# A change to a kernel

A Trainium2 kernel in raw Bass. Each change is traced through the code before it is run; then its result is given, and at the end why.

## The inputs

From the reference program:

~~~python
D_MODEL = 1024
BATCH = 1
SEQ = 1024
DEPTH = 1
DEC_BATCH = 8
DEC_SEQ = 4
PAST_LEN = 2048
PAGE_SIZE = 128
NORM_EPS = 1e-6
GDN_HEADS = 8
GDN_DK = 128
GDN_DV = 128
GDN_CONV = 4
GDN_CHUNK = 64
GDN_QK_WIDTH = GDN_HEADS * GDN_DK
GDN_WIDTH = GDN_HEADS * GDN_DV
GDN_CONV_DIM = 2 * GDN_QK_WIDTH + GDN_WIDTH
SWA_Q_HEADS = 16
SWA_KV_HEADS = 4
SWA_HEAD_DIM = 64
SWA_GROUP = SWA_Q_HEADS // SWA_KV_HEADS
SWA_WIDTH = SWA_Q_HEADS * SWA_HEAD_DIM
SWA_KV_WIDTH = SWA_KV_HEADS * SWA_HEAD_DIM
WINDOW = 128
IN_SIZES = (GDN_QK_WIDTH, GDN_QK_WIDTH, GDN_WIDTH, GDN_WIDTH, GDN_HEADS, GDN_HEADS, SWA_WIDTH, SWA_KV_WIDTH, SWA_KV_WIDTH, D_MODEL, D_MODEL)
IN_DIM = sum(IN_SIZES)
N_GROUPS = 4
EXPERTS_PER_GROUP = 8
N_EXPERTS = N_GROUPS * EXPERTS_PER_GROUP
TOP_K = 2
EXPERT_FF = 512
MOE_BLOCK = 128
kernel_name = 'hybrid_gdn_swa_sink_hmoe_step'
~~~

The reference program's inputs, by name, type and shape:

~~~text
x_prompt: float32 [1, 1024, 1024]
x_sample: float32 [8, 4, 1024]
state_gdn: float32 [1, 8, 8, 128, 128]
state_conv: float32 [1, 8, 3, 3072]
cache_k_win: float32 [1, 8, 128, 4, 64]
cache_v_win: float32 [1, 8, 128, 4, 64]
c_prompt: float32 [1, 1024]
c_sample: float32 [8, 1024]
w_ada: float32 [1, 1024, 6144]
b_ada: float32 [1, 6144]
g_mix_pre: float32 [1, 1024]
g_mix_post: float32 [1, 1024]
g_ffn_pre: float32 [1, 1024]
g_ffn_post: float32 [1, 1024]
w_in: float32 [1, 1024, 7696]
conv_w: float32 [1, 4, 3072]
a_log: float32 [1, 8]
dt_bias: float32 [1, 8]
gdn_norm: float32 [1, 128]
sinks: float32 [1, 16]
w_br_gdn: float32 [1, 1024, 1024]
w_br_swa: float32 [1, 1024, 1024]
w_out: float32 [1, 1024, 1024]
w_group: float32 [1, 1024, 4]
b_group: float32 [1, 4]
w_router: float32 [1, 1024, 32]
b_router: float32 [1, 32]
w_gate: float32 [1, 32, 1024, 512]
w_up: float32 [1, 32, 1024, 512]
w_down: float32 [1, 32, 512, 1024]
~~~

## The kernel

This version passes the check below. Parts that the changes do not touch are left out, as marked.

~~~python
from contextlib import ExitStack
import concourse.bass as bass
from concourse import mybir
ACT = mybir.ActivationFunctionType
ALU = mybir.AluOpType
AX_X = mybir.AxisListType.X
F32 = mybir.dt.float32
F32R = mybir.dt.float32r
I32 = mybir.dt.int32
U32 = mybir.dt.uint32
P = 128
D = 1024
KD = D // P
T = 1024
NB, TS = 8, 4
NS = NB * TS
NT = T // P
TA = T + NS
H, DK = 8, 128
CONV = 4
QH, KVH, DH = 16, 4, 64
GQ = QH // KVH
WIN = 128
NG, EG = 4, 8
NE = NG * EG
FF = 512
# ... lines 27 to 48 left out
    def sb(self, name, shape, dt=F32):
        return self.ctx.enter_context(self.nc.sbuf_tensor(name, shape, dt))
# ... lines 51 to 53 left out
        at = -(-self.nc.sbuf_base // 32) * 32
# ... lines 55 to 58 left out
    def sem(self, name):
        return self.ctx.enter_context(self.nc.semaphore(name))
def constants(nc, c, pool):
    steps = []
    def ones(ap):
# ... lines 64 to 66 left out
    def select(ap, op, fill, base, pattern, channel):
        steps.append(lambda: nc.gpsimd.affine_select(out=ap, in_=ap, compare_op=op, fill=fill, base=base,
                                                     pattern=pattern, channel_multiplier=channel))
# ... lines 70 to 98 left out
    for n, step in enumerate(steps):
# ... lines 100 to 102 left out
def front(nc, c, x_prompt, x_sample, c_prompt, c_sample, w_ada, b_ada, g_pre, w_in, a_log, dt_bias, conv_w, state_conv):
    R = 1 + NB
# ... lines 105 to 114 left out
    with ExitStack() as ctx:
# ... lines 116 to 119 left out
        brow, two = k.sb("ada_bias", [1, 6 * D]), k.sb("ada_two", [1, R])
# ... lines 121 to 132 left out
        B = [k.psum(f"fr_b{n}") for n in range(8)]
# ... lines 134 to 144 left out
        va, vb, vv, vp = k.sem("ab_act"), k.sem("ab_act2"), k.sem("ab_dve"), k.sem("ab_pe")
        src = kmajor(w_ada[0])
        xT = lambda n: B[4 + n // 2][:, (n % 2) * TG:(n % 2 + 1) * TG]
        with nc.Block() as block:
            @block.sync
            def _(sp):
                def load(n):
                    g, kk = divmod(n, KD)
                    sp.dma_start(w[n % RING][:], src[:, kk, g * GC:(g + 1) * GC]).then_inc(w_loaded[n % RING], 16)
# ... lines 154 to 278 left out
                def step(ins):
                    n[0] += 1
                    ins.then_inc(vv, 1)
                    dve.wait_ge(vv, n[0])
# ... lines 283 to 374 left out
def delta_prompt(nc, c, w_in, gdn_norm, out_state):
# ... lines 376 to 382 left out
    with ExitStack() as ctx:
# ... lines 384 to 386 left out
        hh, hl = c.hh, c.hT_r
# ... lines 388 to 394 left out
        gn = k.sb("gd_gn", [P, 1])
        S = k.sb("gd_S", [P, P])
        vn = k.sb("gd_vn", [P, P])
        grp = lambda n: [k.sb(f"gd_{n}{g}", [P, C4]) for g in range(2)]
        E, DT, qd, qkm, AT, Y, YT, T1, k2, kdt, vt = (grp(n) for n in (
            "E", "DT", "qd", "qkm", "AT", "Y", "YT", "T1", "k2", "kdt", "vt"))
        nwT = k2
# ... lines 402 to 408 left out
        pv = k.psum("gd_pv")
        sem = k.sem
# ... lines 411 to 414 left out
        halo, staged, qk_taps, qk_proj, qk_evac, v_proj, v_evac, z_proj, z_evac = (sem("gd_" + n) for n in (
# ... lines 416 to 425 left out
        wt, nw, s_zero, vps, vns, sps, ss, o_sq, o_sum, o_log, o_root, o_gate, o_done, stored = (sem("gd_" + n) for n in (
# ... lines 427 to 445 left out
        with nc.Block() as block:
# ... lines 447 to 453 left out
            def _(sp):
                def load(t, j):
                    sp.dma_start(w[t][:], wsrc[:, :, bass.ds(j * P + (CQ, CK, CV, CZ)[t], P)]).then_inc(w_loaded[t], 16)
# ... lines 457 to 494 left out
            def _(pool):
# ... lines 496 to 519 left out
                nc.gpsimd.affine_select(out=Ib[:], in_=Ib[:], compare_op=ALU.not_equal, fill=1.0, base=0, pattern=[[1, BS], [-1, BS]],
                                        channel_multiplier=0).then_inc(eyes, 1)
# ... lines 522 to 525 left out
            def _(act):
# ... lines 527 to 564 left out
                def body(i, nxt):
# ... lines 566 to 572 left out
                    for t in range(2):
                        for g in range(2):
                            n = i * 4 + t * 2 + g + 1
                            act.wait_ge(summed, n)
                            nc.scalar.activation(th[t][:, g * C4:(g + 1) * C4], X[g][t][:], ACT.Ln,
                                                 scale=float(DK) if t == 0 else 1.0, bias=c.bias[:, 2 - t:3 - t]).then_inc(logged, 1)
# ... lines 579 to 679 left out
                    def step(ins, n):
                        ins.then_inc(solving, 1)
                        dve.wait_ge(solving, i * STEPS + (n + 1))
# ... lines 683 to 784 left out
            def _(pe):
# ... lines 786 to 830 left out
                def body(i, nxt):
                    pe.wait_ge(z_evac, i * 3 + 3)
                    pe.wait_ge(staged, i * 2 + 1)
# ... lines 834 to 842 left out
                    for t in range(2):
                        pe.wait_ge(squared, i * 2 + t + 1)
                        for g in range(2):
                            nc.tensor.matmul(X[g][t][:], c.ones[:], th[t][:, g * C4:(g + 1) * C4], start=True, stop=True).then_inc(summed, 1)
# ... lines 847 to 871 left out
                    for l in (4, 5, 6):
# ... lines 873 to 897 left out
                        for g in range(2):
# ... lines 899 to 901 left out
                            if l < 6:
                                quad(X[g][0], YT[g], T1[g]).then_inc(p2, 1)
# ... lines 904 to 910 left out
                    for g in range(2):
# ... lines 912 to 914 left out
                        quad(pp[g], k2[g], YT[g]).then_inc(wt, 1)
# ... lines 916 to 920 left out
                    for ch in range(NT):
# ... lines 922 to 927 left out
                        nc.tensor.matmul(pv[:, 0:P], nwT[g][:, at], S[:], start=False, stop=True).then_inc(vps, 1)
# ... lines 929 to 931 left out
                        pe.wait_ge(vns, i * 8 + ch + 1)
                        nc.tensor.matmul(X[g][0][:, at], vn[:], qkm[g][:, at], start=False, stop=True)
                        nc.tensor.matmul(pps[:, 0:P], kdt[g][:, at], vn[:], start=True, stop=True).then_inc(sps, 1)
# ... lines 935 to 937 left out
                    for g in range(2):
                        pe.wait_ge(o_sq, i * 2 + g + 1)
                        nc.tensor.matmul(X[g][1][:], c.ones[:], T1[g][:], start=True, stop=True).then_inc(o_sum, 1)
                pe.wait_ge(w_low, 1)
                for n in range(KD):
                    pe.wait_ge(h_low, n + 1)
                    for u in range(3):
                        for v, (a, b) in enumerate(passes(0, n, slice(u * C3, (u + 1) * C3))):
                            last = nc.tensor.matmul((pps, pv, pp[0])[u][:, 0:C3], a, b, start=(n == 0 and v == 0), stop=(n == KD - 1 and v == 2))
                        if n == KD - 1:
                            last.then_inc(qk_proj, 1)
                for t in (1, 3):
                    for u in range(3):
                        for half in range(2):
                            project(t, u, half, 0)
                heads(body)(pe)
def delta_sample(nc, c, w_in, gdn_norm, state_gdn, out_state, out_conv_p, out_conv_s):
    HS = H * NS
    with ExitStack() as ctx:
        k = Kit(nc, ctx)
        y = k.sb("ds_y", [P, 3 * H, NB, TS])
        tmp = k.sb("ds_tmp", [P, 3 * H, NB, TS])
        sq = k.sb("ds_sq", [P, 2 * HS])
# ... lines 961 to 969 stand in the diff
        kt, k2, vt = (tok3[:, n * H * P:(n + 1) * H * P] for n in range(3))
        kdt = kt
        RC = NB * (CONV - 1)
        strip = k.sb("co_strip", [P, 3 * H, NB, CONV - 1])
        strip_p = k.sb("co_strip_p", [P, CONV - 1, 3 * H])
# ... lines 975 to 992 stand in the diff
        wv, wv_r = k.sb_reused("ds_wv", [P, KD, KV])
# ... lines 994 to 1006 stand in the diff
                def load(h):
                    sp.dma_start(S[h % WAYS][:], state_gdn[0, :, h].rearrange("s k v -> k s v")).then_inc(s_loaded[h % WAYS], 16)
                sp.dma_start(wv[:], kmajor(w_in[0])[:, :, CVB:CVB + KV]).then_inc(wv_loaded, 16)
                for h in range(WAYS):
                    load(h)
                sp.dma_start(gn[:], gdn_norm.rearrange("a d -> d a")).then_inc(gn_loaded, 16)
                sp.dma_start(c.wk[:], kmajor(w_in[0])[:, :, CKB:CKB + P]).then_inc(wk_loaded, 16)
                for a in range(2):
                    for t in range(2):
                        at = CQB + (a * GQ + t) * DH
                        sp.dma_start(c.wq[:, :, t * P + a * DH:t * P + (a + 1) * DH], kmajor(w_in[0])[:, :, at:at + DH]).then_inc(wk_loaded, 16)
# ... lines 1018 to 1033 stand in the diff
                n = [0]
                def step(ins):
                    n[0] += 1
                    ins.then_inc(pools, 1)
                    pool.wait_ge(pools, n[0])
                nc.gpsimd.tensor_copy(strip_p[:], c.preP[:].rearrange("p s h j -> p j (s h)")).then_inc(packed, 1)
                nc.gpsimd.tensor_copy(strip[:], c.preS[:, :, :, TS:TS + CONV - 1]).then_inc(packed, 1)
# ... lines 1041 to 1068 stand in the diff
                    act.wait_ge(v_mul, n + 1)
                    src, dst = (B[VB[n]][:, 0:KV], c.vtok[:, n + 1, :]) if n < NT else (B[VB[n]][0:NS, 0:KV], c.vS[:])
                    nc.scalar.activation(dst, src, ACT.Copy).then_inc(v_out, 1)
                for m in range(4):
                    act.wait_ge(co_turned, m + 1)
                    nc.scalar.activation(rows_s[:, m * 512:(m + 1) * 512], B[m][0:RC, :], ACT.Copy).then_inc(co_out, 1)
                act.wait_ge(wv_loaded, 16)
# ... lines 1076 to 1081 left out
                act.wait_ge(vec, 7)
                nc.scalar.activation(tmp[:], y[:], ACT.Tanh, scale=0.5).then_inc(act_s, 1)
                nc.scalar.activation(zt[:], c.zS[:], ACT.Tanh, scale=0.5).then_inc(act_s, 1)
                nc.scalar.preload_act_table_set('natural_log_exp_and_others')
                act.wait_ge(vec, 8)
                nc.scalar.activation(sq[:], yf[:, 0:2 * HS], ACT.Square).then_inc(act_s, 1)
                act.wait_ge(pes, 1)
                nc.scalar.activation(sq[:, 0:HS], B[0][:, 0:HS], ACT.Ln, scale=float(DK), bias=c.bias[:, 2:3])
                nc.scalar.activation(sq[:, HS:2 * HS], B[0][:, HS:2 * HS], ACT.Ln, bias=c.bias[:, 1:2]).then_inc(act_s, 1)
                act.wait_ge(act_s, 4)
                nc.scalar.activation(sq[:], sq[:], ACT.Exp, scale=-0.5).then_inc(act_s, 1)
                act.wait_ge(pes, 2)
                nc.scalar.activation(EG[:], B[1][:, 0:HS], ACT.Exp).then_inc(act_s, 1)
                act.wait_ge(vec, 12)
                nc.scalar.activation(DT[:], E[:], ACT.Exp).then_inc(act_s, 1)
                for n in range(4):
# ... lines 1098 to 1116 stand in the diff
            def _(dve):
                n = [0]
                def step(ins):
                    n[0] += 1
                    ins.then_inc(vec, 1)
                    dve.wait_ge(vec, n[0])
                taps = c.taps[:].rearrange("p s h j -> p (s h) j")
                tap = lambda j: taps[:, :, j:j + 1].unsqueeze(3).to_broadcast([P, 3 * H, NB, TS])
                step(nc.vector.tensor_tensor(y[:], c.preS[:, :, :, 0:TS], tap(0), ALU.mult))
                for j in range(1, CONV):
                    step(nc.vector.tensor_tensor(tmp[:], c.preS[:, :, :, j:j + TS], tap(j), ALU.mult))
                    step(nc.vector.tensor_tensor(y[:], y[:], tmp[:], ALU.add))
                dve.wait_ge(act_s, 1)
                step(nc.vector.scalar_tensor_tensor(yf, tmp[:].rearrange("p n b r -> p (n b r)"), 1.0, yf, ALU.add, ALU.mult))
                dve.wait_ge(act_s, 2)
                step(nc.vector.scalar_tensor_tensor(zt[:], zt[:], 1.0, c.zS[:], ALU.add, ALU.mult))
                dve.wait_ge(act_s, 5)
                step(nc.vector.tensor_tensor(yf[:, 0:2 * HS], yf[:, 0:2 * HS], sq[:], ALU.mult))
# ... lines 1135 to 1141 stand in the diff
                step(nc.vector.tensor_tensor(AT[:], B[2][0:NS, 0:HS], DT[:], ALU.mult))
                step(nc.vector.tensor_tensor(h3(AT[:]), h3(AT[:]), par(c.beta).to_broadcast([NS, H, NS]), ALU.mult))
                step(nc.vector.tensor_tensor(qkm[:], B[3][0:NS, 0:HS], DT[:], ALU.mult))
                step(nc.vector.tensor_tensor(h3(a0[:]), h3(AT[:]), m8(c.levels[:, 0]), ALU.mult))
                step(nc.vector.tensor_tensor(h3(a1[:]), h3(AT[:]), m8(c.levels[:, 1]), ALU.mult))
                step(nc.vector.tensor_tensor(h3(YT[:]), m8(c.ident[:]), h3(a0[:]), ALU.subtract))
                dve.wait_ge(kvT, 1)
                dve.wait_ge(co_stored, 32)
                for m in range(2):
                    at = slice(m * 512, (m + 1) * 512)
                    step(nc.vector.tensor_copy(kt[:, at], B[4 + m][0:NS, :]))
                    step(nc.vector.tensor_scalar(vt[:, at], B[6 + m][0:NS, :], 0.5, None, ALU.mult))
                step(nc.vector.tensor_tensor(h3(k2), h3(kt), par(c.eg).to_broadcast([NS, H, P]), ALU.mult))
                step(nc.vector.tensor_tensor(h3(kdt), h3(kt), par(c.kd).to_broadcast([NS, H, P]), ALU.mult))
                dve.wait_ge(pes, 5)
# ... lines 1157 to 1183 stand in the diff
            def _(pe):
                def heads(f):
                    for h in range(H):
                        last = f(h, slice(h * NS, (h + 1) * NS))
                    last.then_inc(pes, 1)
                q = lambda h: yf[:, h * NS:(h + 1) * NS]
                kk = lambda h: yf[:, HS + h * NS:HS + (h + 1) * NS]
                def strips(m):
                    for n in range(4 * m, 4 * m + 4):
                        last = nc.tensor.transpose(B[m % 4][0:RC, (n % 4) * P:(n % 4 + 1) * P], strip[:, n].rearrange("p b j -> p (b j)"), c.ident[:])
                    last.then_inc(co_turned, 1)
                def values(t):
                    at, dst = (slice(t * P, (t + 1) * P), B[VB[t]][:, 0:KV]) if t < NT else (slice(T, TA), B[VB[t]][0:NS, 0:KV])
                    for n in range(KD):
                        for v, (a, x) in enumerate(((c.hh, wvh), (c.hT_r, wvh), (c.hh, wv_r))):
                            last = nc.tensor.matmul(dst, a[:, n, at], x[:, n, :], start=(n == 0 and v == 0), stop=(n == KD - 1 and v == 2))
                    last.then_inc(v_mul, 1)
# ... lines 1201 to 1207 left out
                nc.tensor.transpose(B[2][0:3 * H * (CONV - 1), 0:P], strip_p[:].rearrange("p j n -> p (j n)"), c.ident[:]).then_inc(co_turned, 1)
                pe.wait_ge(co_out, 7)
                pe.wait_ge(act_s, 3)
                nc.tensor.matmul(B[0][:], c.ones[:], sq[:], start=True, stop=True).then_inc(pes, 1)
# ... lines 1212 to 1214 left out
                pe.wait_ge(vec, 10)
                heads(lambda h, at: nc.tensor.matmul(B[2][0:NS, at], kk(h), kk(h), start=True, stop=True))
                heads(lambda h, at: nc.tensor.matmul(B[3][0:NS, at], kk(h), q(h), start=True, stop=True))
                pe.wait_ge(v_out, 1)
                for s in range(2):
                    for h in range(H):
                        at = (s + 1) * HS + h * NS
                        last = nc.tensor.transpose(B[4 + 2 * s + h // 4][0:NS, (h % 4) * P:(h % 4 + 1) * P], yf[:, at:at + NS], c.ident[:])
                last.then_inc(kvT, 1)
                values(1)
                pe.wait_ge(act_s, 6)
                pe.wait_ge(vec, 12)
                values(2)
                pe.wait_ge(vec, 20)
                heads(lambda h, at: nc.tensor.matmul(B[2][0:NS, at], a0[:, at], c.ident[0:NS, 0:NS], start=True, stop=True))
                pe.wait_ge(v_out, 2)
# ... lines 1231 to 1270 stand in the diff
    C3 = TA // 3
    ITS, PAIRS = KVH, KVH // 2
    NBLOCKS = ITS * NT
    with ExitStack() as ctx:
        k = Kit(nc, ctx)
        wq1, wq1_r = k.sb_reused("wp_wq1", [P, KD, 2 * P])
        wq, wq_r = (c.wq, wq1), (c.wq_r, wq1_r)
        wqh = (c.wqh, k.sb("wp_wqh1", [P, KD, 2 * P], F32R))
        wk, wk_r, wkh = c.wk, c.wk_r, c.wkh
        qT = k.sb("wp_qT", [P, 2, T])
        kT = k.sb("wp_kT", [P, WIN + T])
        mask = k.sb("wp_mask", [P, 2, W2])
# ... lines 1283 to 1288 left out
        pv, pj = k.psum("wp_values"), k.psum("wp_proj_psum")
# ... lines 1290 to 1322 left out
        with nc.Block() as block:
            @block.sync
            def _(sp):
                def load_q(i):
                    for a in range(2):
                        at = CQB + ((i // 2) * 2 + a) * GQ * DH + (i % 2) * 2 * DH
                        for t in range(2):
                            sp.dma_start(wq[i % 2][:, :, t * P + a * DH:t * P + (a + 1) * DH], src[:, :, at + t * DH:at + (t + 1) * DH]).then_inc(q_loaded[i % 2], 16)
                def load_k(pr):
                    sp.dma_start(wk[:], src[:, :, CKB + pr * P:CKB + (pr + 1) * P]).then_inc(k_loaded, 16)
# ... lines 1333 to 1335 left out
                for n, cache in ((8, cache_k), (9, cache_v)):
                    sp.dma_start(outs[n][0, :, 0:WIN - TS].rearrange("b w h d -> b w (h d)"), cache[0, :, TS:WIN].rearrange("b w h d -> b w (h d)")).then_inc(old, 16)
                sp.dma_start(outs[5][0, 0].rearrange("w h d -> w (h d)"), c.vtok[:, NT, :]).then_inc(stored, 16)
                for s_ in range(NB):
                    sp.dma_start(outs[9][0, s_, WIN - TS:WIN].rearrange("w h d -> w (h d)"), c.vS[s_ * TS:(s_ + 1) * TS, :]).then_inc(stored, 16)
# ... lines 1341 to 1348 left out
                for s_ in range(NB):
                    sp.dma_start(outs[8][0, s_, WIN - TS:WIN].rearrange("w h d -> w (h d)"), ks[s_ * TS:(s_ + 1) * TS, :]).then_inc(stored, 16)
# ... lines 1351 to 1354 left out
            def _(pool):
# ... lines 1356 to 1361 left out
                for ap, base, pattern, channel in ((mask[:], 0, [[0, 2], [1, W2]], -1), (mask[:], WIN, [[0, 2], [-1, W2]], 1)):
                    n += 1
                    nc.gpsimd.affine_select(out=ap, in_=ap, compare_op=ALU.is_ge, fill=NEG, base=base, pattern=pattern, channel_multiplier=channel).then_inc(made, 1)
                    pool.wait_ge(made, n)
                nc.gpsimd.memset(mask[:, 0, 0:WIN], NEG).then_inc(made, 1)
# ... lines 1367 to 1369 left out
                pool.dma_start(c.yb[NE * P:NSLOT].rearrange("(b p) d -> p b d", p=P), zero[:].unsqueeze(1).to_broadcast([P, NOV, D])).then_inc(padded, 16)
                for n in range(NBLOCKS):
                    pool.wait_ge(recip, n + 1)
                    nc.gpsimd.tensor_tensor(s[n % 3][:], s[n % 3][:], rd[n % 2][:].unsqueeze(2).to_broadcast([P, GQ, W2]), ALU.mult).then_inc(normed, 1)
                pool.wait_ge(padded, 32)
            @block.scalar
            def _(act):
                def high_q(i):
                    act.wait_ge(q_loaded[i % 2], 64 * ((i + 1) // 2))
                    nc.scalar.activation(wqh[i % 2][:], wq[i % 2][:], ACT.Copy).then_inc(q_high, 1)
                def high_k(pr):
                    act.wait_ge(k_loaded, 16 * pr)
                    nc.scalar.activation(wkh[:], wk[:], ACT.Copy).then_inc(k_high, 1)
# ... lines 1383 to 1427 left out
            def _(dve):
                def low_q(i):
                    dve.wait_ge(q_high, i)
                    nc.vector.tensor_tensor(wq_r[i % 2][:], wq[i % 2][:], wqh[i % 2][:].bitcast(F32), ALU.subtract).then_inc(q_low, 1)
                def low_k(pr):
                    dve.wait_ge(k_high, pr)
                    nc.vector.tensor_tensor(wk_r[:], wk[:], wkh[:].bitcast(F32), ALU.subtract).then_inc(k_low, 1)
# ... lines 1435 to 1439 left out
                def outcopy(n):
                    i, q = divmod(n, NT)
                    dve.wait_ge(pvs, n + 1)
                    nc.vector.tensor_copy(c.obT[:, 2 * i:2 * i + 2, q * P:(q + 1) * P], pv[:, 0:2 * P].rearrange("p (t q) -> p t q", t=2)).then_inc(outs_, 1)
# ... lines 1444 to 1448 left out
                for n in range(NBLOCKS + 3):
                    i, q = divmod(n, NT)
                    b = n % 2
                    if n < NBLOCKS:
# ... lines 1453 to 1455 left out
                        for m in range(2):
                            nc.vector.scalar_tensor_tensor(s[n % 3][:].rearrange("p (t a) k -> p a t k", a=2)[:, m], sc[b][m][:].rearrange("p (g k) -> p g k", g=2), SCALE,
                                                           mask[:, min(q, 1), :].unsqueeze(1).to_broadcast([P, 2, W2]), ALU.mult, ALU.add).then_inc(masked, 1)
# ... lines 1459 to 1482 left out
            def _(pe):
# ... lines 1484 to 1508 left out
                def scores(n):
# ... lines 1510 to 1513 left out
                    for g in range(GQ):
                        half = slice(g % 2 * DH, (g % 2 + 1) * DH)
# ... lines 1516 to 1527 left out
                def values(n):
                    i, q = divmod(n, NT)
                    pe.wait_ge(t_act, n + 1)
                    pe.wait_ge(t_dve, n + 1)
                    if n >= 1:
                        pe.wait_ge(outs_, n)
                    for par in range(2):
                        h = (i // 2) * 2 + par
                        for m in range(2):
                            last = nc.tensor.matmul(pv[par * DH:(par + 1) * DH, 0:2 * P], c.vtok[:, q + m, h * DH:(h + 1) * DH],
                                                    pt[n % 2][m][:].rearrange("p (t a q) -> p t a q", t=2, a=2)[:, :, par, :], start=(m == 0), stop=(m == 1))
                    last.then_inc(pvs, 1)
# ... lines 1540 to 1553 left out
def window_sample(nc, c, w_in, cache_v, sinks):
    KV = KVH * DH
    NK = WIN + NS
# ... lines 1557 to 1559 left out
    with ExitStack() as ctx:
# ... lines 1561 to 1570 left out
        mask = k.sb("ws_mask", [P, NK])
# ... lines 1572 to 1574 left out
        B = [k.psum(f"ws_b{n}") for n in range(8)]
        v_loaded, sk_loaded, oa_loaded, rest_loaded = (k.sem("ws_" + n) for n in ("v_loaded", "sk_loaded", "oa_loaded", "oa_rest_loaded"))
        pools, vec, spread, kts, scored, turned, valued, exped, pts, oa_out = (k.sem("ws_" + n) for n in (
            "pool", "dve", "spread", "k_turned", "scored", "turned", "values", "exp", "pt", "oa_out"))
        kt_out = [k.sem(f"ws_kt_out{b}") for b in range(2)]
        with nc.Block() as block:
# ... lines 1581 to 1594 left out
                def step(ins):
                    n[0] += 1
                    ins.then_inc(pools, 1)
                    pool.wait_ge(pools, n[0])
# ... lines 1599 to 1611 left out
            def _(pe):
# ... lines 1613 to 1623 left out
                for pr in range(2):
                    for a in range(2):
                        half = slice(a * DH, (a + 1) * DH)
                        nc.tensor.matmul(B[6 + a][:, pr * NK + WIN:(pr + 1) * NK], qn[half, pr].rearrange("p x r -> p (x r)"), c.kS[half, pr, :], start=True, stop=True)
                for y in range(NB // 2):
                    pe.wait_ge(kt_out[y % 2], y // 2 + 1)
                    for pr in range(2):
                        for w in range(2):
                            for a in range(2):
                                half = slice(a * DH, (a + 1) * DH)
# ... lines 1634 to 1679 left out
                def step(ins):
                    n[0] += 1
                    ins.then_inc(vec, 1)
                    dve.wait_ge(vec, n[0])
# ... lines 1684 to 1718 left out
def merge(nc, c, w_in, w_br_gdn, w_br_swa):
    G = 3
    R = TA // G
    FT = D // P
    STEPS = G * FT
    with ExitStack() as ctx:
# ... lines 1725 to 1753 left out
        with nc.Block() as block:
            @block.sync
            def _(sp):
                def load(q, at):
                    if q == 3:
                        for a in range(2):
                            for pr in range(KVH // 2):
                                sp.dma_start(wl[3][a * DH:(a + 1) * DH, pr * GQ:(pr + 1) * GQ, :], swa[a, pr, :, :, bass.ds(at, P)]).then_inc(w_loaded[3], 16)
                        return
                    src, c0 = sources[q]
                    sp.dma_start(wl[q][:], src[:, :, bass.ds(at + c0, P)]).then_inc(w_loaded[q], 16)
# ... lines 1765 to 1832 left out
            def _(dve):
# ... lines 1834 to 1839 left out
                def half(q, s, b):
                    dve.wait_ge(tanhed, s * 2 + (q + 1))
                    dve.wait_ge(mul, s * 4 + (q + 3))
                    dve.wait_ge(added, s)
                    nc.vector.scalar_tensor_tensor((ma, mb)[q][b][:], (ta, tb)[q][b][:], 1.0, pm[b][2 + q][:, 0:R], ALU.add, ALU.mult).then_inc(halved, 1)
# ... lines 1845 to 1866 left out
def out_project(nc, c, x_prompt, x_sample, w_out, g_post, g_pre, w_group, b_group, w_router, b_router):
    NL = NG + NE
    with ExitStack() as ctx:
# ... lines 1870 to 1874 left out
        gate, scale, shift = (k.sb("op_" + n, [P, 2, D]) for n in ("gate", "scale", "shift"))
# ... lines 1876 to 2051 left out
def route(nc, c, w_gate, w_up, w_down):
    NT1 = NT + 1
    L = c.logits
    with ExitStack() as ctx:
# ... lines 2056 to 2059 left out
        E = k.sb("rt_E", [P, NT1, NE])
        m1, m2, best = k.sb("rt_m1", [P, NT1]), k.sb("rt_m2", [P, NT1]), k.sb("rt_best", [P, NT1])
        M = [k.sb(f"rt_M{n}", [P, NT1, NE]) for n in range(2)]
        both, pre = k.sb("rt_both", [P, NT1, NE]), k.sb("rt_pre", [P, NT1, NE])
# ... lines 2064 to 2076 left out
        made, vec, exped, ranked, counted, overs, placed = (k.sem("rt_" + n) for n in (
# ... lines 2078 to 2080 left out
        with nc.Block() as block:
# ... lines 2082 to 2104 left out
            def _(pe):
                pe.wait_ge(vec, 35)
                flat = lambda ap: ap.rearrange("p t e -> p (t e)")
# ... lines 2108 to 2120 left out
            def _(dve):
                v = nc.vector
                def step(ins):
                    steps[0] += 1
                    ins.then_inc(vec, 1)
                    dve.wait_ge(vec, steps[0])
# ... lines 2127 to 2193 left out
                for m in range(2):
                    half = slice(m * NT1, (m + 1) * NT1)
# ... lines 2196 to 2208 left out
def experts(nc, c, w_gate, w_up, w_down):
    with ExitStack() as ctx:
# ... lines 2211 to 2219 left out
        th, two, gu = (k.sb("ex_" + n, [P, FF]) for n in ("th", "two", "gu"))
# ... lines 2221 to 2244 left out
        with nc.Block() as block:
            @block.sync
            def _(sp):
                def load(e, b, u):
                    sp.dma_start(unit_tile(wl[b][u], u), expert_unit(w_gate, w_up, w_down, u, e)).then_inc(w_loaded[b][u], 16)
# ... lines 2250 to 2428 left out
def overflow_experts(nc, c, g_post, w_gate, w_up, w_down):
    with ExitStack() as ctx:
# ... lines 2431 to 2436 left out
        th, two, gu, actT = (k.sb("ov_" + n, [P, FF]) for n in ("th", "two", "gu", "actT"))
# ... lines 2438 to 2533 left out
def combine(nc, c, y_prompt, y_sample):
    WAYS = 4
# ... lines 2536 to 2662 left out
    c.ident, c.ones, c.upper, c.before = (k.sb(n, [P, P]) for n in ("ident", "ones", "upper", "before"))
    c.seq_ones, c.seq_upper = k.sb("seq_ones", [NS, NS]), k.sb("seq_upper", [NS, NS])
    c.levels = k.sb("levels", [P, 7, P])
    c.bias = k.sb("bias", [P, 5])
# ... lines 2667 to 2670 left out
    at = (TOP - EARLY - 12544) // 32 * 32
# ... lines 2672 to 2679 left out
    c.wk = nc.alloc_sbuf_tensor_at("wp_wk", [P, KD, P], F32, offset=at)
    c.wk_r = nc.alloc_sbuf_tensor_at("wp_wk_r", [P, KD, P], F32R, offset=at)
    c.wkh = nc.alloc_sbuf_tensor_at("wp_wkh", [P, KD, P], F32R, offset=at + 4096)
    c.wq = nc.alloc_sbuf_tensor_at("wp_wq0", [P, KD, 2 * P], F32, offset=at + 8192)
    c.wq_r = nc.alloc_sbuf_tensor_at("wp_wq0_r", [P, KD, 2 * P], F32R, offset=at + 8192)
    c.wqh = nc.alloc_sbuf_tensor_at("wp_wqh0", [P, KD, 2 * P], F32R, offset=at + 16384)
def program(nc, x_prompt, x_sample, state_gdn, state_conv, cache_k_win, cache_v_win, c_prompt, c_sample, w_ada, b_ada,
            g_mix_pre, g_mix_post, g_ffn_pre, g_ffn_post, w_in, conv_w, a_log, dt_bias, gdn_norm, sinks, w_br_gdn,
            w_br_swa, w_out, w_group, b_group, w_router, b_router, w_gate, w_up, w_down, outs, upto=99):
# ... lines 2689 to 2708 left out
                c.hh = k.sb("hh", [P, KD, TA], F32R)
# ... lines 2710 to 2738 left out
def kernel(**inputs):
# ... lines 2740 to 2748 left out
    outs = [nc.dram_tensor(f"out_{i}_dram", shape, mybir.dt.from_np(np.dtype(dtype)), kind="ExternalOutput").ap()
# ... lines 2750 to 2753 left out
~~~

## The check

Each version is built for the chip and then run in the instruction-level simulator with its race detector on. The run must end, and the outputs must be finite and agree with the reference within bounds. A version can fail by a data race, a semaphore race, a deadlock, NaN or inf, wrong values, a read of memory that it has not written, or a refusal by the build. The simulator fills memory that was never written with NaN and refuses most reads of bytes that still belong to an earlier tile. The race detector takes semaphore waits and drains, with what follows from them, as order. Queue order serves between TensorE's matmuls and transposes, except in the row-tile case below; on another engine it does not order a compute instruction's write after an earlier compute instruction's read, whatever the distance. It also counts as data races, when nothing orders them, two engines on one PSUM bank and 32-partition quadrant, reads included; two matmuls from different row tiles of one tiling mode into one bank and quadrant; and two Pool instructions in which different Q7 cores both read or both write the same 16 partitions, the cores being counted from each operand's start partition. A wait on an engine's compute instruction covers its earlier compute instructions. Most reads of SBUF or PSUM bytes last written under another tensor's name are refused, padding included.

## Change 1, to the kernel above

~~~diff
--- before.py
+++ after.py
@@ -961,9 +961,8 @@
         gn = k.sb("ds_gn", [P, 1])
         zt = k.sb("ds_zt", [P, HS])
         EG = k.sb("ds_EG", [P, HS])
-        qd = k.sb("ds_qd", [P, HS])
-        nwT = k.sb("ds_nwT", [P, HS])
-        bm = k.sb("ds_blockmask", [P, NB, NS])
+        wq = k.sb("ds_wq", [P, H, NB, 2, TS])
+        two = lambda ap, n: ap.rearrange("p h s a t -> p (h s) a t")[:, :, n, :]
         cm = k.sb("ds_colmask", [NS, NB])
         E, DT, AT, qkm, a0, a1, Y, YT, T1 = (k.sb(f"ds_{n}", [NS, HS]) for n in ("E", "DT", "AT", "qkm", "a0", "a1", "Y", "YT", "T1"))
         tok3 = k.sb("ds_tok3", [NS, 3 * H * P])
@@ -975,18 +974,21 @@
         rows_s = tok3[0:RC, :]
         rows_p = k.sb("co_rows_p", [3 * H * (CONV - 1), P])
         o1, r, osq = (k.sb(f"ds_{n}", [P, HS]) for n in ("o1", "r", "osq"))
-        WAYS = 4
+        WAYS = 5
         S = [k.sb(f"ds_S{b}", [P, NB, P]) for b in range(WAYS)]
-        nwm = [k.sb(f"ds_nwm{b}", [P, NB, NS]) for b in range(2)]
+        wT = [k.sb(f"ds_wT{b}", [P, NS]) for b in range(2)]
         vn = [k.sb(f"ds_vn{b}", [NS, P]) for b in range(2)]
-        vnm = [k.sb(f"ds_vnm{b}", [NS, NB, P]) for b in range(2)]
+        kdm = [k.sb(f"ds_kdm{b}", [NS, NB, P]) for b in range(2)]
         B = [k.psum(f"ds_b{n}") for n in range(8)]
-        pv, pS, pO = [B[0], B[1]], [[B[2], B[3]], [B[4], B[5]]], B[6]
+        pv, pS, pA = B[0], [[B[2], B[3]], [B[4], B[5]]], [B[6], B[7]]
+        a5 = [pA[b][:, 0:HS].rearrange("p (j s a t) -> p j s a t", s=NB, a=2, t=TS) for b in range(2)]
+        half = lambda ap, b: ap.rearrange("p (j b s t) -> p b j s t", b=2, s=NB, t=TS)[:, b]
+        flat = lambda ap: ap.rearrange("p (x t) -> p x t", t=TS)
         gn_loaded, vec, act_s, pes, pools = k.sem("ds_gn_loaded"), k.sem("ds_dve"), k.sem("ds_act"), k.sem("ds_pe"), k.sem("ds_pool")
         s_loaded, s_stored = ([k.sem(f"ds_s_{n}{b}") for b in range(WAYS)] for n in ("loaded", "stored"))
         kvT = k.sem("ds_kv_turned")
-        staged, vps, vns, vms, sps, decayed, updated = (k.sem("ds_" + n) for n in (
-            "staged", "vp", "vn", "vm", "sp", "decayed", "updated"))
+        read, wts, vps, vns, kdms, sps, decayed, updated = (k.sem("ds_" + n) for n in (
+            "state_read", "w_out", "vp", "vn", "kd_masked", "sp", "decayed", "updated"))
         v_mul, v_out = k.sem("ds_values_mul"), k.sem("ds_values_out")
         packed, co_turned, co_out, co_stored = (k.sem("co_" + n) for n in ("packed", "turned", "out", "stored"))
         KV = KVH * DH
@@ -994,13 +996,13 @@
         wvh = k.sb("ds_wvh", [P, KD, KV], F32R)
         wv_loaded, wv_high, wv_low = (k.sem("ds_wv_" + n) for n in ("loaded", "high", "low"))
         wk_loaded, wk_high = k.sem("ds_wk_loaded"), k.sem("ds_wk_high")
-        VB = (4, 0, 1, 0, 1, 4, 5, 6, 7)
+        VB = (4, 0, 1, 0, 1, 1, 1, 1, 1)
         yf = y[:].rearrange("p n b r -> p (n b r)")
         h3 = lambda ap, q=NS: ap.rearrange("p (h q) -> p h q", h=H)
         par = lambda ap: ap[0:NS, :, NT:NT + 1]
         m8 = lambda ap: ap[0:NS, 0:NS].unsqueeze(1).to_broadcast([NS, H, NS])
-        def pairs():
-            return [(i, [(2 * i + b, b, (2 * i + b) % WAYS, (2 * i + b) // WAYS) for b in range(2)]) for i in range(H // 2)]
+        def states():
+            return [(h, h % 2, h % WAYS, h // WAYS) for h in range(H)]
         with nc.Block() as block:
             @block.sync
             def _(sp):
@@ -1018,16 +1020,16 @@
                 sp.wait_ge(co_out, 7)
                 sp.dma_start(out_conv_s[0].rearrange("b j n -> (b j) n"), rows_s).then_inc(co_stored, 16)
                 sp.dma_start(out_conv_p[0, 0].rearrange("j (n p) -> (j n) p", p=P), rows_p[:]).then_inc(co_stored, 16)
-                for i, two in pairs():
-                    for h, b, w, u in two:
-                        sp.wait_ge(updated, 2 * h + 2)
-                        sp.dma_start(out_state[0, :, h].rearrange("s k v -> k s v"), S[w][:]).then_inc(s_stored[w], 16)
-                    for h, b, w, u in two:
-                        if h + WAYS < H:
-                            sp.wait_ge(s_stored[w], 16 * (u + 1))
-                            load(h + WAYS)
+                def reload(h):
+                    sp.wait_ge(s_stored[h % WAYS], 16)
+                    load(h + WAYS)
+                for h, b, w, u in states():
+                    sp.wait_ge(updated, 2 * h + 2)
+                    sp.dma_start(out_state[0, :, h].rearrange("s k v -> k s v"), S[w][:]).then_inc(s_stored[w], 16)
+                    if 1 <= h <= H - WAYS:
+                        reload(h - 1)
                 for w in range(WAYS):
-                    sp.wait_ge(s_stored[w], 16 * (H // WAYS))
+                    sp.wait_ge(s_stored[w], 16 * ((H - 1 - w) // WAYS + 1))
                 sp.wait_ge(co_stored, 32)
             @block.gpsimd
             def _(pool):
@@ -1041,28 +1043,22 @@
                 step(nc.gpsimd.memset(c.vtok[:, 0, :], 0.0))
                 pool.wait_ge(wv_high, 1)
                 nc.gpsimd.tensor_tensor(wv_r[:], wv[:], wvh[:].bitcast(F32), ALU.subtract).then_inc(wv_low, 1)
-                step(nc.gpsimd.memset(bm[:], 1.0))
-                step(nc.gpsimd.affine_select(out=bm[:], in_=bm[:], compare_op=ALU.is_ge, fill=0.0, base=0, pattern=[[-TS, NB], [1, NS]], channel_multiplier=0))
-                step(nc.gpsimd.affine_select(out=bm[:], in_=bm[:], compare_op=ALU.is_ge, fill=0.0, base=TS - 1, pattern=[[TS, NB], [-1, NS]], channel_multiplier=0))
                 step(nc.gpsimd.memset(cm[:], 1.0))
                 step(nc.gpsimd.affine_select(out=cm[:], in_=cm[:], compare_op=ALU.is_ge, fill=0.0, base=0, pattern=[[-TS, NB]], channel_multiplier=1))
                 step(nc.gpsimd.affine_select(out=cm[:], in_=cm[:], compare_op=ALU.is_ge, fill=0.0, base=TS - 1, pattern=[[TS, NB]], channel_multiplier=-1))
+                def mask(h):
+                    if h >= 2:
+                        pool.wait_ge(sps, 2 * h - 2)
+                    nc.gpsimd.tensor_tensor(kdm[h % 2][:], kdt[:, h * P:(h + 1) * P].unsqueeze(1).to_broadcast([NS, NB, P]), cm[:].unsqueeze(2).to_broadcast([NS, NB, P]), ALU.mult).then_inc(kdms, 1)
+                pool.wait_ge(vec, 26)
+                mask(0)
+                mask(1)
                 pool.wait_ge(act_s, 9)
-                def stage(i, two):
-                    for hh, b, w, u in two:
-                        if i:
-                            pool.wait_ge(vps, (i - 1) * 2 + b + 1)
-                        nc.gpsimd.tensor_tensor(nwm[b][:], bm[:], nwT[:, hh * NS:(hh + 1) * NS].unsqueeze(1).to_broadcast([P, NB, NS]), ALU.mult).then_inc(staged, 1)
-                def decay(i, two):
-                    for hh, b, w, u in two:
-                        pool.wait_ge(sps, i * 4 + b * 2 + 2)
-                        nc.gpsimd.tensor_tensor(S[w][:], S[w][:], EG[:, hh * NS:(hh + 1) * NS].rearrange("p (s r) -> p s r", r=TS)[:, :, TS - 1:TS].to_broadcast([P, NB, P]), ALU.mult).then_inc(decayed, 1)
-                groups = pairs()
-                stage(*groups[0])
-                for i, two in groups:
-                    if i + 1 < H // 2:
-                        stage(*groups[i + 1])
-                    decay(i, two)
+                for h, b, w, u in states():
+                    pool.wait_ge(read, h + 1)
+                    nc.gpsimd.tensor_tensor(S[w][:], S[w][:], EG[:, h * NS:(h + 1) * NS].rearrange("p (s r) -> p s r", r=TS)[:, :, TS - 1:TS].to_broadcast([P, NB, P]), ALU.mult).then_inc(decayed, 1)
+                    if h + 2 < H:
+                        mask(h + 2)
             @block.scalar
             def _(act):
                 def values(n):
@@ -1098,19 +1094,31 @@
                     values(n)
                 act.wait_ge(pes, 6)
                 nc.scalar.activation(T1[:], B[2][0:NS, 0:HS], ACT.Copy).then_inc(act_s, 1)
-                for n in range(4, 7):
-                    values(n)
                 act.wait_ge(pes, 8)
-                nc.scalar.activation(nwT[:], B[0][:, 0:HS], ACT.Copy, scale=-1.0).then_inc(act_s, 1)
-                for n in range(7, NT + 1):
-                    values(n)
-                act.wait_ge(wk_loaded, 80)
-                nc.scalar.activation(c.wkh[:], c.wk[:], ACT.Copy).then_inc(wk_high, 1)
-                nc.scalar.activation(c.wqh[:], c.wq[:], ACT.Copy).then_inc(wk_high, 1)
+                nc.scalar.activation(two(wq[:], 0), flat(B[0][:, 0:HS]), ACT.Copy, scale=-1.0).then_inc(act_s, 1)
+                values(4)
+                def w_out(h):
+                    act.wait_ge(read, h + 1)
+                    if h >= 2:
+                        act.wait_ge(vps, h - 1)
+                    nc.scalar.activation(flat(wT[h % 2][:]), a5[h % 2][:, h // 2, :, 0, :], ACT.Copy).then_inc(wts, 1)
+                w_out(0)
+                for h in range(H):
+                    if h + 1 < H:
+                        w_out(h + 1)
+                    if h + 5 <= NT:
+                        values(h + 5)
+                    if h == 4:
+                        act.wait_ge(wk_loaded, 80)
+                        nc.scalar.activation(c.wkh[:], c.wk[:], ACT.Copy).then_inc(wk_high, 1)
+                    if h == 5:
+                        nc.scalar.activation(c.wqh[:], c.wq[:], ACT.Copy).then_inc(wk_high, 1)
                 act.wait_ge(sps, 2 * H)
-                nc.scalar.activation(osq[:], pO[:, 0:HS], ACT.Square).then_inc(act_s, 1)
+                for b in range(2):
+                    last = nc.scalar.activation(half(osq[:], b), a5[b][:, :, :, 1, :], ACT.Square)
+                last.then_inc(act_s, 1)
                 act.wait_ge(pes, 9)
-                nc.scalar.activation(r[:], B[7][:, 0:HS], ACT.Ln, scale=1.0 / DK, bias=c.bias[:, 0:1]).then_inc(act_s, 1)
+                nc.scalar.activation(r[:], B[1][:, 0:HS], ACT.Ln, scale=1.0 / DK, bias=c.bias[:, 0:1]).then_inc(act_s, 1)
                 act.wait_ge(act_s, 11)
                 nc.scalar.activation(r[:], r[:], ACT.Exp, scale=-0.5).then_inc(act_s, 1)
             @block.vector
@@ -1135,7 +1143,7 @@
                 dve.wait_ge(act_s, 6)
                 step(nc.vector.tensor_tensor(h3(E[:]), h3(B[1][0:NS, 0:HS]), par(c.gsum).to_broadcast([NS, H, NS]), ALU.subtract))
                 step(nc.vector.tensor_scalar(E[:], E[:], 0.0, None, ALU.min))
-                step(nc.vector.tensor_tensor(qd[:], yf[:, 0:HS], EG[:], ALU.mult))
+                step(nc.vector.tensor_tensor(two(wq[:], 1), flat(yf[:, 0:HS]), flat(EG[:]), ALU.mult))
                 dve.wait_ge(act_s, 7)
                 step(nc.vector.tensor_tensor(h3(DT[:]), h3(DT[:]), m8(c.seq_upper[:]), ALU.mult))
                 dve.wait_ge(pes, 4)
@@ -1157,27 +1165,27 @@
                 step(nc.vector.tensor_tensor(h3(Y[:]), m8(c.ident[:]), h3(B[2][0:NS, 0:HS]), ALU.subtract))
                 dve.wait_ge(pes, 7)
                 step(nc.vector.tensor_tensor(YT[:], YT[:], B[3][0:NS, 0:HS], ALU.subtract))
-                for i, two in pairs():
-                    for hh, b, w, u in two:
-                        dve.wait_ge(vps, hh + 1)
-                        nc.vector.tensor_scalar(vn[b][:], pv[b][0:NS, 0:P], c.hpar[0:NS, 2, hh, NT:NT + 1], None, ALU.mult).then_inc(vns, 1)
-                        dve.wait_ge(vns, hh + 1)
-                        nc.vector.tensor_tensor(vnm[b][:], vn[b][:].unsqueeze(1).to_broadcast([NS, NB, P]), cm[:].unsqueeze(2).to_broadcast([NS, NB, P]), ALU.mult).then_inc(vms, 1)
-                    for hh, b, w, u in two:
-                        dve.wait_ge(decayed, hh + 1)
-                        for m in range(2):
-                            at = slice(m * 4, (m + 1) * 4)
-                            nc.vector.tensor_tensor(S[w][:, at, :], S[w][:, at, :], pS[b][m][:].rearrange("p (s v) -> p s v", s=4), ALU.add).then_inc(updated, 1)
-                    if i == 0:
+                for h, b, w, u in states():
+                    dve.wait_ge(vps, h + 1)
+                    if h >= 2:
+                        dve.wait_ge(sps, 2 * h - 2)
+                    nc.vector.tensor_scalar(vn[b][:], pv[0:NS, 0:P], c.hpar[0:NS, 2, h, NT:NT + 1], None, ALU.mult).then_inc(vns, 1)
+                    dve.wait_ge(decayed, h + 1)
+                    for m in range(2):
+                        dve.wait_ge(sps, 2 * h + m + 1)
+                        at = slice(m * 4, (m + 1) * 4)
+                        nc.vector.tensor_tensor(S[w][:, at, :], S[w][:, at, :], pS[b][m][:].rearrange("p (s v) -> p s v", s=4), ALU.add).then_inc(updated, 1)
+                    if h == 4:
                         dve.wait_ge(wk_high, 1)
                         nc.vector.tensor_tensor(c.wk_r[:], c.wk[:], c.wkh[:].bitcast(F32), ALU.subtract)
-                    elif i < 3:
+                    elif h in (5, 6):
                         dve.wait_ge(wk_high, 2)
-                        at = slice((i - 1) * KD // 2, i * KD // 2)
+                        at = slice((h - 5) * KD // 2, (h - 4) * KD // 2)
                         nc.vector.tensor_tensor(c.wq_r[:, at, :], c.wq[:, at, :], c.wqh[:, at, :].bitcast(F32), ALU.subtract)
                 dve.wait_ge(gn_loaded, 16)
                 dve.wait_ge(act_s, 10)
-                step(nc.vector.scalar_tensor_tensor(o1[:], pO[:, 0:HS], gn[:, 0:1], zt[:], ALU.mult, ALU.mult))
+                nc.vector.scalar_tensor_tensor(half(o1[:], 0), a5[0][:, :, :, 1, :], gn[:, 0:1], half(zt[:], 0), ALU.mult, ALU.mult)
+                step(nc.vector.scalar_tensor_tensor(half(o1[:], 1), a5[1][:, :, :, 1, :], gn[:, 0:1], half(zt[:], 1), ALU.mult, ALU.mult))
                 dve.wait_ge(act_s, 12)
                 step(nc.vector.scalar_tensor_tensor(c.oaS[:], h3(o1[:]), 0.5, h3(r[:]), ALU.mult, ALU.mult))
             @block.tensor
@@ -1231,40 +1239,42 @@
                 values(3)
                 pe.wait_ge(vec, 27)
                 heads(lambda h, at: nc.tensor.matmul(B[2][0:NS, at], a1[:, at], Y[:, at], start=True, stop=True))
-                pe.wait_ge(v_out, 3)
-                values(4)
                 pe.wait_ge(act_s, 8)
                 heads(lambda h, at: nc.tensor.matmul(B[3][0:NS, at], T1[:, at], YT[:, at], start=True, stop=True))
-                values(5)
-                values(6)
                 pe.wait_ge(vec, 28)
                 pe.wait_ge(v_out, 4)
                 heads(lambda h, at: nc.tensor.matmul(B[0][:, at], k2[:, h * P:(h + 1) * P], YT[:, at], start=True, stop=True))
-                values(7)
-                values(8)
+                values(4)
                 pe.wait_ge(act_s, 9)
+                def read_state(h):
+                    w = h % WAYS
+                    pe.wait_ge(s_loaded[w], 16 * (h // WAYS + 1))
+                    for s in range(NB):
+                        last = nc.tensor.matmul(a5[h % 2][:, h // 2, s].rearrange("p a t -> p (a t)"), S[w][:, s, :], wq[:, h, s].rearrange("p a t -> p (a t)"),
+                                                start=(s == 0), stop=False, skip_group_check=True)
+                    last.then_inc(read, 1)
+                read_state(0)
+                for h, b, w, u in states():
+                    if h + 1 < H:
+                        read_state(h + 1)
+                    pe.wait_ge(wts, h + 1)
+                    nc.tensor.matmul(pv[0:NS, 0:P], wT[b][:], c.ident[:], start=True, stop=False)
+                    nc.tensor.matmul(pv[0:NS, 0:P], YT[:, h * NS:(h + 1) * NS], vt[:, h * P:(h + 1) * P], start=False, stop=True).then_inc(vps, 1)
+                    if h + 5 <= NT:
+                        pe.wait_ge(v_out, h + 5)
+                        values(h + 5)
+                    pe.wait_ge(vns, h + 1)
+                    nc.tensor.matmul(a5[b][:, h // 2, :, 1, :], vn[b][:], flat(qkm[:, h * NS:(h + 1) * NS]), start=False, stop=True, skip_group_check=True)
+                    pe.wait_ge(kdms, h + 1)
+                    if h >= 2:
+                        pe.wait_ge(updated, 2 * h - 2)
+                    for s in range(NB):
+                        last = nc.tensor.matmul(pS[b][s // 4][:, (s % 4) * P:(s % 4 + 1) * P], kdm[b][:, s, :], vn[b][:], start=True, stop=True)
+                        if s % 4 == 3:
+                            last.then_inc(sps, 1)
                 pe.wait_ge(v_out, NT + 1)
-                for i, two in pairs():
-                    for hh, b, w, u in two:
-                        pe.wait_ge(staged, hh + 1)
-                        if i:
-                            pe.wait_ge(vns, i * 2)
-                        pe.wait_ge(s_loaded[w], 16 * (u + 1))
-                        for s in range(NB):
-                            nc.tensor.matmul(pv[b][0:NS, 0:P], nwm[b][:, s, :], S[w][:, s, :], start=(s == 0), stop=False)
-                        nc.tensor.matmul(pv[b][0:NS, 0:P], YT[:, hh * NS:(hh + 1) * NS], vt[:, hh * P:(hh + 1) * P], start=False, stop=True).then_inc(vps, 1)
-                    for hh, b, w, u in two:
-                        pe.wait_ge(vms, hh + 1)
-                        if i:
-                            pe.wait_ge(updated, i * 4)
-                        for s in range(NB):
-                            at = slice(hh * NS + s * TS, hh * NS + (s + 1) * TS)
-                            nc.tensor.matmul(pO[:, at], S[w][:, s, :], qd[:, at], start=(s == 0), stop=False, skip_group_check=True)
-                        nc.tensor.matmul(pO[:, hh * NS:(hh + 1) * NS], vn[b][:], qkm[:, hh * NS:(hh + 1) * NS], start=False, stop=True, skip_group_check=True)
-                        for m in range(2):
-                            nc.tensor.matmul(pS[b][m][:], kdt[:, hh * P:(hh + 1) * P], vnm[b][:, m * 4:(m + 1) * 4, :].rearrange("p s v -> p (s v)"), start=True, stop=True).then_inc(sps, 1)
                 pe.wait_ge(act_s, 10)
-                nc.tensor.matmul(B[7][:, 0:HS], c.ones[:], osq[:], start=True, stop=True).then_inc(pes, 1)
+                nc.tensor.matmul(B[1][:, 0:HS], c.ones[:], osq[:], start=True, stop=True).then_inc(pes, 1)
 def window_prompt(nc, c, w_in, sinks, cache_k, cache_v, outs):
     W2 = 2 * WIN
     SCALE = DH ** -0.5
~~~

### Trace

1. The hunks in order.
- Buffers: `qd`, `nwT`, `bm` go and `wq` [P,8,8,2,4] comes. `nwm` becomes `wT`, `vnm` becomes `kdm`, and `WAYS` goes 4 to 5.
- Banks: `pv` is B[0], `pS` is B[2..5], `pA` is B[6], B[7]. `VB` sends values 4 to 8 to B[1].
- Semaphores: `read`, `wts`, `kdms` are new; `staged`, `vms` go.
- Sync: store and reload per head.
- Pool: `bm` steps go; `mask` and decay come.
- ACT: `wq` half 0, `w_out`, values interleaved, two Squares.
- DVE: `wq` half 1, per-head update, two final products.
- PE: `read_state`, identity turn of `wT`, masked-key products.

2. Space. Removed: 3072 bytes (`qd`, `nwT`, `bm`) and 2048 (`nwm`). Added: 2048 (`wq`), 256 (`wT`), 4096 (fifth S). `kdm` equals `vnm`. Net growth is 1280 bytes per partition. Semaphores grow by three in total.

3. Algebra. `read_state(h)` uses S (k by v) as the stationary operand and eight columns (a,t) of `wq` as moving. Output column a=0 is minus S^T w, a=1 is S^T qd. `wT` is [v, 32 tokens]; the product with `c.ident` gives [32, v] in `pv`, and `YT`,`vt` is added. The old block mask summed the same terms. `kdm[b][:, s, :]` transposed times `vn` gives the state increment of sequence s; masking keys instead of values leaves it unchanged.

4. Written bits in `pA`. Does `start=(s == 0)` destroy another head's sum? Head 0 is in B[6], head 1 in B[7], head 2 in B[6]. The PE order is read 0, read 1, vn product 0, read 2, vn product 1, read 3. Head 0's accumulation, `start=False`, comes before read 2 clears B[6]'s bits. The Trainium skill's PSUM page says that clearing touches bits over the bank and quadrants, not data, so finished columns of j=0 survive. Columns s=1..7 find clear bits and overwrite; the vn product then finds bits set on a=1 columns and adds. Last two trips: vn 6 in B[6] and vn 7 in B[7] follow their own reads. Values are right.

5. Bank sharing on `pA`. ACT `w_out(h)` reads B[6+h%2] after `read >= h+1`. The next PE write to that bank is vn product h, behind `pe.wait_ge(wts, h + 1)`. Read h+2 is later still. At the end ACT waits `sps >= 16`, and DVE reads both banks only after `act_s >= 10`, carried by the second Square. No pair overlaps.

6. B[0] and B[1]. ACT copies B[0] to `wq` as act_s 9, which PE waits for before the loop; `pv` of head h follows the previous trip's `vns >= h`. `values(4)` in B[1] follows `v_out >= 4`, so values 2 has left. At h=0, values 5 waits `v_out >= 5`; at h=3, values 8 waits 8. The final B[1] product waits 9. B[4..7] held transposes read by vec 24, and PE has waited vec 28 before `pA` or `pS` is written; B[2] and B[3] were last read at act_s 8, vec 27 and 28. All freed.

7. Is `vec >= 26` the right count for `kdt`? Convolution gives 7, `yf` 8, `zt` 9, normalised 10, E 11 and 12, `wq` half 13, DT 14, AT 15 and 16, qkm 17, a0 18, a1 19, YT 20, four token copies 24, k2 25, kdt 26. It is exact. Vec 13 and act_s 9 cover both halves of `wq` before read 0, and each half keeps its predecessor's step number.

8. Slot reuse. `wT[b]`: `w_out(h)` waits `vps >= h-1`, covering head h-2. `vn[b]` and `kdm[b]`: `sps >= 2*h-2` is the last increment of head h-2, after its vn product too. `pS[b]`: `updated >= 2*h-2` covers both halves of head h-2. DVE reads B[2] after `sps >= 2h+1` while PE writes B[3]: separate banks.

9. State slots. Pool decays after `read >= h+1`, DVE adds after `decayed >= h+1`, sync stores after `updated >= 2h+2`. Sync trips h=1,2,3 reload heads 5,6,7 into slots 0,1,2 after `s_stored >= 16`. PE waits 32 on those slots. Final store waits are 32,32,32,16,16 for w=0..4, matching 2,2,2,1,1 stores. Each reload is also ordered after the PE wait at 16, through read, decayed, updated and the store, so the DMA semaphore is never met by a later load's parts.

10. Can the loops lock? Pool trip 0 decays 0, then `mask(2)` waits `sps >= 2`, which PE reaches with kdms 1 and vns 1. Pool then decays 1, DVE reaches updated 4. PE trip 2 needs kdms 3 and updated 2, both available. Trip 4: read 5 needs load 5, issued after updated 4. ACT then does `w_out(5)` and wk_high 1, which DVE awaits only after issuing vns 5. ACT trip 5 needs read 7, from PE trip 5, whose trip 4 needs vns 5, kdms 5 and updated 6. DVE trip 5 has issued vns 6 before wk_high 2. Last trip: ACT trip 7 has no further work, PE reaches sps 16, ACT Square follows. No cycle.

11. Removed `bm` steps lower the `pools` total by three. No printed engine other than Pool waits on `pools`; any such wait in lines left out cannot be judged. `cm` is read only on Pool now, behind each `step` wait. The two initial masks write different buffers, and all Pool operands start at partition 0, so the cores keep the same partitions.

12. Operand shapes. `half(osq)` and the `a5` slices are [P,4,8,4], three free dimensions, equal on each side, and the final products take one PSUM tensor, one SBUF tensor and `gn`. The ISA layout on the Trainium skill's SBUF page holds up to four pairs, and here each of these views merges to two free dimensions. `two(...)` and the `flat(...)` views used with it are [P,64,4]. The vn product writes [P,8,4] with stride 8 and streams [32,8,4]. `a5[...][h//2, s]` merges to 8 contiguous columns. GpSimd touches no PSUM. All legal.

13. First final product carries no increment. The `step` on the second covers it, since a wait on an engine's compute instruction covers its earlier compute instructions. Half 0 and half 1 of `o1` are disjoint. The `wq_r` halves at h=5 and 6 are 0:4 and 4:8, after both copies.

14. Weighing: no fault was found. The riskiest new access is the accumulation of the vn product onto `pA` between two bank-clearing reads, closed by the PE order with `read_state(h + 1)` going to the other bank. Residual risk is the 1280 bytes of growth and unseen waits. The forecast is a pass.

Verdict before the run: it passes the check (chance of passing: 86 in 100).

### Result

The version passed the check. It also gave the right result on a Trainium2 chip.

## Why change 1 passed

A near version failed with a data race:

~~~text
PsumBankConflict: PSUM bank conflict (core 0): Activation READ(ds_b6) and the earlier PE WRITE(ds_b6) both use PSUM bank 6, partitions 0-31, and nothing orders them: the earlier instruction is PE instruction #4067 and engine Activation is only synchronized with PE instructions through #4059.
Prior Instruction I-3754 :  PE Matmult out=[dt.float32@ds_b6_set+120:[[512, 128], [1, 8]]] in=[dt.float32@ds_wq_set+120:[[512, 128], [1, 8]], dt.float32@ds_S1_set+896:[[1024, 128], [1, 128]]] start_tensor_calc=False stop_tensor_calc=False tile_size=(128, 128) tile_position=(0, 0)  update:S[ds_state_read]++1
[cut]
~~~

From that version to this one (the hunks that bear on the fault; 4 others are left out):

~~~diff
--- before.py
+++ after.py
@@ -981,6 +981,7 @@
         kdm = [k.sb(f"ds_kdm{b}", [NS, NB, P]) for b in range(2)]
         B = [k.psum(f"ds_b{n}") for n in range(8)]
-        pv, pS, pA = [B[0], B[1]], [[B[2], B[3]], [B[4], B[5]]], B[6]
-        a5 = pA[:].rearrange("p (h s a t) -> p h s a t", h=H, s=NB, a=2)
+        pv, pS, pA = B[0], [[B[2], B[3]], [B[4], B[5]]], [B[6], B[7]]
+        a5 = [pA[b][:, 0:HS].rearrange("p (j s a t) -> p j s a t", s=NB, a=2, t=TS) for b in range(2)]
+        half = lambda ap, b: ap.rearrange("p (j b s t) -> p b j s t", b=2, s=NB, t=TS)[:, b]
         flat = lambda ap: ap.rearrange("p (x t) -> p x t", t=TS)
         gn_loaded, vec, act_s, pes, pools = k.sem("ds_gn_loaded"), k.sem("ds_dve"), k.sem("ds_act"), k.sem("ds_pe"), k.sem("ds_pool")
@@ -996,5 +997,5 @@
         wv_loaded, wv_high, wv_low = (k.sem("ds_wv_" + n) for n in ("loaded", "high", "low"))
         wk_loaded, wk_high = k.sem("ds_wk_loaded"), k.sem("ds_wk_high")
-        VB = (4, 0, 1, 0, 7, 7, 7, 7, 7)
+        VB = (4, 0, 1, 0, 1, 1, 1, 1, 1)
         yf = y[:].rearrange("p n b r -> p (n b r)")
         h3 = lambda ap, q=NS: ap.rearrange("p (h q) -> p h q", h=H)
@@ -1101,5 +1102,5 @@
                     if h >= 2:
                         act.wait_ge(vps, h - 1)
-                    nc.scalar.activation(flat(wT[h % 2][:]), a5[:, h, :, 0, :], ACT.Copy).then_inc(wts, 1)
+                    nc.scalar.activation(flat(wT[h % 2][:]), a5[h % 2][:, h // 2, :, 0, :], ACT.Copy).then_inc(wts, 1)
                 w_out(0)
                 for h in range(H):
@@ -1247,5 +1251,5 @@
                     pe.wait_ge(s_loaded[w], 16 * (h // WAYS + 1))
                     for s in range(NB):
-                        last = nc.tensor.matmul(pA[:, (h * NB + s) * 2 * TS:(h * NB + s + 1) * 2 * TS], S[w][:, s, :], wq[:, h, s].rearrange("p a t -> p (a t)"),
+                        last = nc.tensor.matmul(a5[h % 2][:, h // 2, s].rearrange("p a t -> p (a t)"), S[w][:, s, :], wq[:, h, s].rearrange("p a t -> p (a t)"),
                                                 start=(s == 0), stop=False, skip_group_check=True)
                     last.then_inc(read, 1)
@@ -1255,13 +1259,11 @@
                         read_state(h + 1)
                     pe.wait_ge(wts, h + 1)
-                    if h >= 2:
-                        pe.wait_ge(vns, h - 1)
-                    nc.tensor.matmul(pv[b][0:NS, 0:P], wT[b][:], c.ident[:], start=True, stop=False)
-                    nc.tensor.matmul(pv[b][0:NS, 0:P], YT[:, h * NS:(h + 1) * NS], vt[:, h * P:(h + 1) * P], start=False, stop=True).then_inc(vps, 1)
+                    nc.tensor.matmul(pv[0:NS, 0:P], wT[b][:], c.ident[:], start=True, stop=False)
+                    nc.tensor.matmul(pv[0:NS, 0:P], YT[:, h * NS:(h + 1) * NS], vt[:, h * P:(h + 1) * P], start=False, stop=True).then_inc(vps, 1)
                     if h + 5 <= NT:
                         pe.wait_ge(v_out, h + 5)
                         values(h + 5)
                     pe.wait_ge(vns, h + 1)
-                    nc.tensor.matmul(a5[:, h, :, 1, :], vn[b][:], flat(qkm[:, h * NS:(h + 1) * NS]), start=False, stop=True, skip_group_check=True)
+                    nc.tensor.matmul(a5[b][:, h // 2, :, 1, :], vn[b][:], flat(qkm[:, h * NS:(h + 1) * NS]), start=False, stop=True, skip_group_check=True)
                     pe.wait_ge(kdms, h + 1)
                     if h >= 2:
~~~

All eight heads once accumulated in one bank; now `read_state(h)` writes `a5[h % 2]`, B[6] for even heads and B[7] for odd.

The easiest place to break is the one-head lookahead: PE issues `read_state(h + 1)` before `pe.wait_ge(wts, h + 1)`, while of the `read` count `w_out(h)` needs only `act.wait_ge(read, h + 1)`.

In the near version both heads used `ds_b6`. The message names PE instruction #4067: its output offset 120 is (1*8+7)*8, the last product of head 1. Activation is synchronized only through #4059, eight products earlier, the end of head 0. The reader is therefore likely `w_out(0)`; the message does not print it. The deciding rule, from the check and the Trainium skill's PSUM page, is that two engines may not overlap on one bank and quadrant, even at different columns.

With `[B[6], B[7]]` the next PE write to the bank being read is the `vn` product of head h, behind the `wts` wait.

The alternation also protects the sums. In one bank, the `start=(s == 0)` of head h+1 clears head h's written bits before its `start=False` product, which would then overwrite instead of add (not run). Now the next clear of that bank follows that product. B[1] takes values 4 to 8, freeing B[7].

The trace in hindsight. The forecast was right. Steps 4 and 5 decided it: step 4 orders the bank-clearing reads against the `vn` products, and step 5 closes the engine overlap with `pe.wait_ge(wts, h + 1)`.

The recounts agree: 1280 bytes of growth, three more semaphores, `vec` 26 for `kdt`, final store waits 32, 32, 32, 16, 16.

Step 2 left the space limit open, and step 11 left open any wait on `pools` in lines not printed. The pass settles both for this build. Step 14 ranked the accumulation first; the near version's run shows that the same alternation also prevents the ACT and PE bank conflict.

To carry over. When a PE product for the next head is issued ahead of another engine's read of the current head, check that the two use different PSUM banks or quadrants or that the read waits for that product, and that no `start=True` clears the bank between a head's partial sum and its last `start=False` product.
